# A change to a kernel

A Trainium2 kernel in raw Bass. Each change is traced through the code before it is run; then its result is given, and at the end why.

## The inputs

From the reference program:

~~~python
D_MODEL = 1024
BATCH = 1
SEQ = 1024
DEPTH = 1
DEC_BATCH = 8
DEC_SEQ = 16
PAST_LEN = 512
CHUNK = 64
MIX_W = D_MODEL // 2
N_BRANCH = 4
CONV_W = 4
EPS = 1e-6
S5_GROUP = 16
S5_GROUPS = MIX_W // S5_GROUP
S5_STATE = 64
GDN_HEADS = 4
GDN_DK = MIX_W // GDN_HEADS
GDN_DV = MIX_W // GDN_HEADS
LRU_BLOCKS = 8
LRU_BW = MIX_W // LRU_BLOCKS
LRU_C = 8.0
SSD_HEADS = 8
SSD_HEADDIM = MIX_W // SSD_HEADS
SSD_GROUPS = 2
SSD_STATE = 128
SSD_CONV_DIM = MIX_W + 2 * SSD_GROUPS * SSD_STATE
N_EXPERTS = 16
N_EXPERT_GROUPS = 4
EXPERTS_PER_GROUP = N_EXPERTS // N_EXPERT_GROUPS
TOP_K = 2
D_EXPERT = D_MODEL // 2
MOE_BLOCK = 128
IN_SPLITS = (MIX_W, 3 * MIX_W, MIX_W, GDN_HEADS, GDN_HEADS, MIX_W, MIX_W, MIX_W, SSD_CONV_DIM, SSD_HEADS, N_BRANCH * D_MODEL)
IN_COLS = sum(IN_SPLITS)
kernel_name = 'hybrid_streaming_encoder_step'
~~~

The reference program's inputs, by name, type and shape:

~~~text
x_prompt: float32 [1, 1024, 1024]
x_sample: float32 [8, 16, 1024]
c_prompt: float32 [1, 1024]
c_sample: float32 [8, 1024]
state_s5_re: float32 [1, 8, 32, 64]
state_s5_im: float32 [1, 8, 32, 64]
state_gdn: float32 [1, 8, 4, 128, 128]
cache_gdn_conv: float32 [1, 8, 3, 1536]
state_lru: float32 [1, 8, 512]
cache_lru_conv: float32 [1, 8, 3, 512]
state_ssd: float32 [1, 8, 8, 64, 128]
cache_ssd_conv: float32 [1, 8, 3, 1024]
norm_mix_w: float32 [1, 1024]
norm_moe_w: float32 [1, 1024]
norm_final_w: float32 [1024]
w_ada: float32 [1, 1024, 6144]
b_ada: float32 [1, 6144]
w_in: float32 [1, 1024, 9232]
s5_a_re: float32 [1, 32, 64]
s5_a_im: float32 [1, 32, 64]
s5_b_re: float32 [1, 32, 64, 16]
s5_b_im: float32 [1, 32, 64, 16]
s5_c_re: float32 [1, 32, 16, 64]
s5_c_im: float32 [1, 32, 16, 64]
s5_log_dt: float32 [1, 32]
s5_d: float32 [1, 512]
s5_w_glu: float32 [1, 512, 512]
gdn_conv_w: float32 [1, 4, 1536]
gdn_a_log: float32 [1, 4]
gdn_dt_bias: float32 [1, 4]
gdn_norm_w: float32 [1, 128]
lru_conv_w: float32 [1, 4, 512]
lru_conv_b: float32 [1, 512]
lru_w_a: float32 [1, 8, 64, 64]
lru_b_a: float32 [1, 512]
lru_w_x: float32 [1, 8, 64, 64]
lru_b_x: float32 [1, 512]
lru_lambda: float32 [1, 512]
ssd_conv_w: float32 [1, 4, 1024]
ssd_conv_b: float32 [1, 1024]
ssd_a_log: float32 [1, 8]
ssd_dt_bias: float32 [1, 8]
ssd_d: float32 [1, 8]
ssd_norm_w: float32 [1, 512]
w_branch: float32 [1, 4, 512, 1024]
w_out: float32 [1, 1024, 1024]
router_w: float32 [1024, 16]
router_bias: float32 [16]
moe_w_gate: float32 [1, 16, 1024, 512]
moe_w_up: float32 [1, 16, 1024, 512]
moe_w_down: float32 [1, 16, 512, 1024]
~~~

## The kernel

This version passes the check below. Parts that the changes do not touch are left out, as marked.

~~~python
import itertools
from contextlib import ExitStack
import numpy as np
import concourse.bass as bass
from concourse import mybir
F32 = mybir.dt.float32
ALU = mybir.AluOpType
ACT = mybir.ActivationFunctionType
AX = mybir.AxisListType
P = 128
D = 1024
KD = D // P
NP_TOK, NSEQ, SLEN = 1024, 8, 16
T = NP_TOK + NSEQ * SLEN
N3 = T // 3
NT = T // P
# ... lines 17 to 24 left out
EPS = 1e-6
# ... lines 26 to 120 left out
    after, slots = {}, {}
# ... lines 122 to 135 left out
ADA_EARLY = 4
# ... lines 137 to 154 left out
        last = c == NT - 1
# ... lines 156 to 177 left out
        last = c == NT - 1
# ... lines 179 to 201 left out
def build(nc, A):
    with ExitStack() as ctx:
# ... lines 204 to 211 left out
        cond = sb("cond", [P, 72])
# ... lines 213 to 229 left out
        W = [cut(0, 4096), cut(4096, 4096)]
        AW = [cut(at, 4096) for at in (0, 4096, 17408, 31232)]
        AWL = AW[2]
        HT = cut(8192, KD * T).rearrange("p (k t) -> p k t", k=KD)
# ... lines 234 to 238 left out
        def bank(b, n=512, w=1):
            return psum[:, 512 * b:512 * b + n]
        def pset(s):
            return psum[:, 1536 * s:1536 * (s + 1)].rearrange("p (b c) -> p b c", b=3)[:, :, 0:N3]
        def tri3(ap):
            return ap.rearrange("p (b c) -> p b c", b=3)
        def c_(name, a=0, n=None):
            o, w = CST[name]
            return cst[:, o + a:o + a + (w if n is None else n)]
        def v_(name, a=0, n=1):
            return vec[:, VEC[name][0] + a:VEC[name][0] + a + n]
        ident, ones = c_("ident"), c_("ones")
        mod3 = mod[:, :].rearrange("p (m s) -> p m s", s=9)
        amul3 = amul[:, :].rearrange("p (w m s) -> p w m s", w=2, s=9)
        def seqs(ap):
            return ap[:, NP_TOK:T].rearrange("p (b t) -> p b t", t=SLEN)
        s_const = sem("s_const"); s_rest = sem("s_rest"); s_x = [sem("s_x%d" % i) for i in range(4)]
        s_first = s_x[3]; o_fill = sem("o_fill"); o_free = sem("o_free"); o_x = sem("o_x"); o_sq = sem("o_sq"); o_acc = sem("o_acc")
        o_ss = sem("o_ss"); o_root = sem("o_root"); o_rs = sem("o_rs"); o_mul = sem("o_mul"); o_h = sem("o_h"); o_lg = sem("o_lg"); o_lgc = sem("o_lgc")
        s_w = [sem("s_w%d" % i) for i in range(2)]
        s_fill = [sem("s_fillA"), sem("s_fillB")]
        s_free = [sem("s_freeA"), sem("s_freeB")]
        s_dve = sem("s_dve"); s_act = sem("s_act")
        s_phase = sem("s_phase")
        s_slot = [sem("s_slot%d" % i) for i in range(4)]; s_awl = sem("s_awl")
        s_zero = sem("s_zero"); s_cond = sem("s_cond"); s_arow = sem("s_arow"); s_aev = sem("s_aev"); s_ada = sem("s_ada"); s_mod = sem("s_mod")
        n_xr = sem("n_xr")
        n_ha = sem("n_ha"); n_rows = sem("n_rows")
        s_sq = sem("s_sq"); s_sq_used = sem("s_sq_used"); s_h = sem("s_h"); s_recip = sem("s_recip")
# ... lines 268 to 301 left out
            def then(self, ins, s=None):
                s = self.own if s is None else s
                self.tell(ins, s)
                self.eng.wait_ge(s, self.n[s.name])
# ... lines 306 to 312 left out
        def wait_fill(eng, name, m):
            s, k = FILL[(name, m)]
            eng.wait_ge(s_fill[s], k + 1)
# ... lines 316 to 324 left out
        def load_pair(sp, a, i, h=0):
            slot = HALF[(a, i, h)][0]
            sp.dma_start(WH[slot], A[a][i // 2][:, 2048 * (i % 2):2048 * (i % 2 + 1)]).then_inc(s_slot[slot], 16)
# ... lines 328 to 330 left out
        def wait_pair(eng, a, i, h=0):
            slot, n = HALF[(a, i, h)]
            eng.wait_ge(s_slot[slot], 16 * (n + 1))
# ... lines 334 to 339 left out
        rs_a, rt_a = cut(tmp0 + 2 * T, T), cut(tmp0 + 3 * T, T)
        tq = tmp0 + 2 * (CW + 1)
        sq_g, rs_g, rt_g = [cut(tq, T), cut(tq + T, T)], cut(tq + 2 * T, T), cut(tq + 3 * T, T)
        acc_a = cut(tmp0 + 4 * T, T)
        adaE = [cut(tmp0 + 5 * T + 512 * i, 512) for i in range(4)]
# ... lines 345 to 477 left out
        def over(ap, n):
            return ap.unsqueeze(2).to_broadcast([ap.shape[0], ap.shape[1], n])
# ... lines 480 to 494 left out
        def pe_tile(pe, name, m, w, src, K):
# ... lines 496 to 504 left out
            last.then_inc(s_fill[s], 1)
        def root_place(f, i):
            return (3 * f + i) % GH, (3 * f + i) // GH
        def act_root(St, name, m, dst, scale, bias):
# ... lines 509 to 511 left out
            nc.scalar.activation(tri3(dst), pset(s), ACT.Sqrt, bias=bias, scale=scale).then_inc(s_free[s], 1)
# ... lines 513 to 515 left out
        def ada_rows(pe, b, w):
# ... lines 517 to 521 left out
            last.then_inc(s_arow, 1)
        def ada_cols(b, at, stage):
# ... lines 524 to 526 left out
            last.then_inc(s_ada, 1)
# ... lines 528 to 545 left out
        def dve_conv(V, n, d, dst, wname, wt, ntile, bias=None):
# ... lines 547 to 619 left out
        def act_blocks(act):
            act_gate(act, 0)
            act.wait_ge(u_add, 7 * len(UNITS))
            for b in range(len(BLOCKS)):
# ... lines 624 to 626 left out
                nc.scalar.activation(bP0[b % 2], block_bank(b, 0), ACT.Copy).then_inc(u_ev, 1)
# ... lines 628 to 670 left out
        def pe_units(pe, u0, u1):
# ... lines 672 to 679 left out
            for u in range(u0, u1):
                a, p, h = UNITS[u]
                n, i = VISIT[u], 7 * u
                lo, hi = HT[:, 0:4], HT[:, 4:8]
# ... lines 684 to 709 left out
        def unit_parts(u, c, src):
            a, p, h = UNITS[u]
            m, q = 2 * p + c // 2, 2 * h + c % 2
            if a in ("xbc", "xc"):
# ... lines 714 to 716 left out
                n = NP_TOK - 3 * NQ4
                return [(d[:, 3 + 3 * NQ4:3 + NP_TOK], src[:, 0:n]),
                        (cb_seq(d)[:, :, 3:3 + SLEN], src[:, n:NQ4].rearrange("p (b t) -> p b t", t=SLEN))]
# ... lines 720 to 724 left out
        def act_products(act, i0, i1):
            for i in range(i0, i1):
# ... lines 727 to 749 left out
                if j == 0 and h == 0 and a in ("xbc", "xc"):
                    for e in range(2):
                        d = cb_s[2 * (p % 2) + e] if a == "xbc" else cb_l[2 * p + e]
                        nc.scalar.activation(cb_seq(d)[:, :, 0:3],
                                             hist[:, 24 * (first + e):24 * (first + e + 1)].rearrange("p (b t) -> p b t", t=3), ACT.Copy)
                src = bank(6 + i % 2)[:, 0:NQ4]
                if j in (1, 2, 4, 5):
                    if u or j == 5:
                        act.wait_ge(u_add, 7 * u + {1: -1, 2: -3, 4: 0, 5: 2}[j])
                    nc.scalar.activation(partial(u)[{1: 0, 2: 1, 4: 2, 5: 0}[j]], src, ACT.Copy).then_inc(u_ev, 1)
# ... lines 760 to 763 left out
                for dst, x in unit_parts(u, c, src):
                    last = nc.scalar.activation(dst, x, ACT.Copy)
# ... lines 766 to 787 left out
        def dve_residual(V, u, i, m):
# ... lines 789 to 791 left out
            g = mod3[:, 16 + m, :]
# ... lines 793 to 797 left out
            w = NP_TOK - t0
            xs = x[:, w:].rearrange("p (b t) -> p b t", t=SLEN)
            t = res_tmp.rearrange("p (b t) -> p b t", t=SLEN)
            V.then(nc.vector.tensor_tensor(t, ps[:, w:].rearrange("p (b t) -> p b t", t=SLEN),
                                           over(g[:, 1:9], SLEN), ALU.mult))
            V.then(nc.vector.scalar_tensor_tensor(out=x[:, 0:w], in0=ps[:, 0:w], scalar=g[:, 0:1], in1=x[:, 0:w],
                                                  op0=ALU.mult, op1=ALU.add))
            V.eng.sem_inc(o_free, 1)
            V.then(nc.vector.tensor_tensor(xs, xs, t, ALU.add), o_x)
        NC7 = NT - 1
        def store_block(act, j):
            act.wait_ge(e_yd, j + 1)
            act.dma_start(y_rows[j * P:(j + 1) * P, :], yb[j % 2]).then_inc(e_st[j % 2], 16)
        @block.sync
        def _(sp):
# ... lines 813 to 821 stand in the diff
            sp.dma_start(W[0][:, 1024:4096], A["qkv"][0][:, 1024:4096]).then_inc(s_w[0], 16)
            sp.dma_start(cst[:, CST_FIRST:NCST], A["cst"][:, CST_FIRST:NCST]).then_inc(s_rest, 16)
            for dst, name in ((hist, "hist"), (wrows, "wrows"), (wrouter, "wrouter")):
                sp.dma_start(dst[:, :], A[name]).then_inc(s_rest, 16)
            sp.wait_ge(s_arow, 2)
            sp.dma_start(W[1], A["qkv"][1]).then_inc(s_w[1], 16)
            for t in range(LATE):
                sp.wait_ge(s_arow, ADA_EARLY + t if t else 3)
                sp.dma_start(AWL, A["ada"][ADA_EARLY + t]).then_inc(s_awl, 16)
                if t == 3:
                    wait_fill(sp, "qkv", 3)
                    sp.dma_start(W[0], A["qkv"][2]).then_inc(s_w[0], 16)
                if t == 6:
# ... lines 835 to 841 left out
            for u in range(LOOP_UNITS):
                if u == LOOP_UNITS - 1:
                    sp.wait_ge(c_ss, NC7)
                    sp.dma_start(A["gdn_p"], cS).then_inc(p_st, 16)
# ... lines 846 to 848 left out
                if u == 9:
                    sp.wait_ge(q_add, NC7 - 1)
                    sp.wait_ge(c_tok, NC7)
                    sp.dma_start(QKV[:, 8:12, 0:NP_TOK], A["gdn_state"][0].rearrange("p (j c) -> p j c", j=4)).then_inc(s_w[1], 16)
            sp.wait_ge(c_ss, NC7 + GH)
            sp.dma_start(A["gdn_s"].rearrange("p (j c) -> p j c", j=4), QKV[:, 8:12, 0:NP_TOK]).then_inc(s_pstate, 16)
# ... lines 855 to 863 left out
            for u in range(UNIT[("gate2", 0, 1)], UNIT[("xc", 0, 0)]):
                if u == UNIT[("gate3", 3, 1)] - 1:
                    sp.wait_ge(d_ss, NC7)
                    sp.dma_start(A["ssd_p"], dH).then_inc(s_pstate, 16)
                if u == UNIT[("gate3", 3, 1)]:
                    sp.wait_ge(s_pstate, 32)
                    sp.wait_ge(d_ss, NC7 + NSEQ)
                    sp.dma_start(A["ssd_s"], W[1]).then_inc(s_pstate, 16)
                    sp.dma_start(rows[:, 0:1024], A["lru_w"][0][:, 0:1024]).then_inc(s_rest, 16)
# ... lines 873 to 875 left out
                if u in state_load:
                    i = state_load[u]
                    after_unit(u)
                    sp.dma_start(WH[2 + i], A["ssd_state"][0][:, 2048 * i:2048 * (i + 1)]).then_inc(s_slot[2 + i], 16)
# ... lines 880 to 931 left out
            for i, (t0, w) in enumerate(SLICES):
                sp.dma_start(X[:, :, t0:t0 + w], A["xT"][:, :, t0:t0 + w]).then_inc(s_x[i], 16)
            for name, t in (("hist_out", hist_out), ("s5_out", s5_out), ("lru_out", lru_out)):
                sp.dma_start(A[name], t[:, :]).then_inc(s_out, 16)
            for c, t0 in enumerate(CHUNK_AT):
                sp.wait_ge(m_htok, 2 * c + 2)
                sp.dma_start(h_rows[t0:t0 + P, :], htok[c % 2]).then_inc(m_hst[c % 2], 16)
                if c == 3:
                    sp.wait_ge(o_fill, 3 * KD)
                    for at, done in ((0, e_wg), (4096, e_wu)):
                        for q in range(2):
                            a = at + 2048 * q
                            sp.dma_start(wset[0][:, a:a + 2048], A["moe"][0][:, a:a + 2048]).then_inc(done[q], 16)
# ... lines 945 to 947 left out
            def part_expert(j, i):
                e = sp.value_load(eint[:, 0, NST * i + j:NST * i + j + 1], min_val=0, max_val=NE - 1)
                return A["moe"][bass.ds(e, 1)].rearrange("a p c -> (a p) c")
# ... lines 951 to 971 left out
            sp.dma_start(gate_p, grow[0:1].to_broadcast([P, D])).then_inc(m_grow, 16)
            sp.wait_ge(m_route, ROUTE_TAB)
            now = None
            for j in range(NST + 1):
# ... lines 976 to 990 left out
                            sp.dma_start(wset[i][:, a:a + 2048], now[0][i][:, a:a + 2048], cond=(now[1][i] > 0)).then_inc(e_wd[q], 16)
                if j == 2:
                    sp.wait_ge(m_grow, 32)
                    for b in range(NSEQ):
                        sp.dma_start(gate_s[SLEN * b:SLEN * (b + 1)], grow[b + 1:b + 2].to_broadcast([SLEN, D])).then_inc(m_grow, 16)
                now = then
            for s, c in enumerate(CHUNKS):
                sp.wait_ge(f_e, s + 1)
                sp.wait_ge(f_w, s + 1)
                sp.dma_start(A["yT"][:, :, c * P:(c + 1) * P], hd(yg[s][1], 8)).then_inc(s_out, 16)
            sp.wait_ge(s_out, 16 * (3 + NT))
# ... lines 1002 to 1011 stand in the diff
                ada_rows(pe, (1, 2, 6, 1)[g], AW[g])
# ... lines 1013 to 1030 stand in the diff
                if ada:
                    pe.wait_ge(s_awl, 16 * (t + 1))
                    if t:
                        pe.wait_ge(s_mod, t)
                    if t == 5:
                        pe.wait_ge(s_zero, 2)
# ... lines 1037 to 1058 stand in the diff
                    if h == 0:
                        pe.wait_ge(s_mod, 5)
                    for n in range(3):
                        last = nc.tensor.matmul(bank(7)[32 * n:32 * n + 32, 0:N3], kpick[:, 4 - h:36 - h],
                                                sq_g[h % 2][:, n * N3:(n + 1) * N3], start=(h == 0), stop=(h == GH - 1))
                    last.then_inc(n_rows if h == GH - 1 else s_sq_used, 1)
                if m == 3:
                    pe.wait_ge(s_rest, 16 * 4)
                    wr = wrows[:, :].rearrange("p (k c) -> p k c", k=KD)
                    for k in range(KD):
                        for n in range(3):
                            last = nc.tensor.matmul(bank(6)[32 * n:32 * n + 16, 0:N3], wr[:, k, :],
                                                    HT[:, k, n * N3:(n + 1) * N3], start=(k == 0), stop=(k == KD - 1))
                    last.then_inc(n_rows, 1)
            signal_phase(pe)
            def spread(dst, r, t0):
                g = slice(r // 32 * 32, r // 32 * 32 + 32)
                return nc.tensor.matmul(dst, ident[g, r:r + 1].to_broadcast([32, P]), rows[g, t0:t0 + P], start=True, stop=True)
# ... lines 1077 to 1083 left out
            for c in range(NT):
# ... lines 1085 to 1095 left out
                for h in range(GH):
                    spread(bank(0)[:, hs[h]], h, t0)
                    spread(bank(1)[:, hs[h]], 76 + h, t0)
# ... lines 1099 to 1246 left out
            for n, a, b, terms in ((0, 0, N3, (4,)), (1, N3, 2 * N3, (4,)), (2, 2 * N3, NP_TOK, (4,)), (2, NP_TOK, T, (4, 8))):
# ... lines 1248 to 1251 left out
            last.then_inc(s_fill[s], 1)
            def spread_roots(f):
# ... lines 1254 to 1261 left out
                last.then_inc(s_fill[s], 1)
# ... lines 1263 to 1345 left out
            last.then_inc(s_fill[s], 1)
# ... lines 1347 to 1350 left out
            for m in range(4):
                pe.wait_ge(s_conv, 20 + m + 1)
                for w, name in ((0, "lru_r"), (1, "lru_i")):
# ... lines 1354 to 1358 left out
                    last.then_inc(s_fill[s], 1)
# ... lines 1360 to 1422 left out
            wo = [W[1 - g].rearrange("p (m k c) -> p m k c", m=4, k=KD) for g in range(2)]
# ... lines 1424 to 1440 left out
            def slice_norm(i):
                pe.wait_ge(o_acc, KD * (i + 2))
# ... lines 1443 to 1445 left out
                nc.tensor.matmul(bank(0 if i == 2 else 4)[:, 0:w], ones, oacc[i % 2][:, 0:w], start=True, stop=True).then_inc(o_ss, 1)
            wr = wrouter[:, :].rearrange("p (k c) -> p k c", k=KD)
            def slice_logits(i):
                t0, w = SLICES[i]
                pe.wait_ge(o_h, KD * (i + 1))
                for k in range(KD):
                    for c in range(w // P):
                        last = nc.tensor.matmul(bank(4)[32 * c:32 * c + 16, 0:P], wr[:, k, :],
                                                HT[:, k, t0 + P * c:t0 + P * (c + 1)], start=(k == 0), stop=(k == KD - 1))
# ... lines 1455 to 1459 left out
            def half_rows(i, h):
# ... lines 1461 to 1464 left out
                for k in range(4):
                    last = nc.tensor.transpose(bank(5 + u % 2)[:, P * k:P * (k + 1)], HT[:, 4 * (h % 2) + k, t0:t0 + P], ident)
# ... lines 1467 to 1507 left out
            nc.tensor.matmul(bank(1)[:, 0:144].rearrange("p (e c) -> p e c", e=NE), ones, by_expert, start=True, stop=True)
            nc.tensor.matmul(bank(0)[:, 0:144].rearrange("p (e c) -> p e c", e=NE), within, by_expert,
                             start=True, stop=True).then_inc(m_turn, 1)
            for c in range(NT):
                last = nc.tensor.matmul(bank(7)[0:16, 201:202], picked[:, 16 * c:16 * c + 16], ones[:, 0:1], start=(c == 0), stop=(c == NT - 1))
# ... lines 1513 to 1515 left out
            nc.tensor.matmul(bank(7)[0:16, 200:201], c_("before")[0:16], ecol[:, 1:2], start=True, stop=True).then_inc(m_turn, 1)
            x_rows(1, 2)
            pe.wait_ge(m_route, ROUTE_POS)
            nc.tensor.matmul(bank(7)[0:1, 256:256 + NB], ones[0:16, 0:1], cmpB[0:16, 0:NB],
# ... lines 1520 to 1581 left out
                    pe.wait_ge(f_e, s - 3)
                    pe.wait_ge(f_w, s - 3)
                for k in range(KD):
                    last = nc.tensor.matmul(bank(2 * (s % 4) + k // 4)[:, P * (k % 4):P * (k % 4 + 1)],
                                            yg[s][0][:, k * P:(k + 1) * P], fdg[s % 2], start=True, stop=True)
                last.then_inc(f_t, 1)
        @block.scalar
        def _(act):
            S = Steps(act, s_act)
            act.wait_ge(s_const, 16 * 3)
            act.wait_ge(s_zero, 1)
# ... lines 1593 to 1614 stand in the diff
                act_products(act, at, at + n)
                at += n
            act.wait_ge(s_rest, 16 * 4)
            for m in range(13):
                if m < 12:
                    act_conv_in(S, "qkv", m, m, cb_g)
                if m == 12:
                    take(4)
                if m:
                    act.wait_ge(s_conv, m)
                    S.then(nc.scalar.activation(QKV[:, m - 1, :], QKV[:, m - 1, :], ACT.Silu))
# ... lines 1626 to 1629 left out
                if 1 <= m <= LATE:
                    act.wait_ge(s_arow, ADA_EARLY + m)
                    nc.scalar.activation(adaL, bank(7 if m <= 5 else 6), ACT.Copy).then_inc(s_aev, 1)
                if m == 9:
                    act.wait_ge(n_rows, 5)
                    for n in range(3):
                        last = nc.scalar.activation(krt[:, n * N3:(n + 1) * N3], bank(7)[32 * n:32 * n + 32, 0:N3],
                                                    ACT.Sqrt, bias=c_("eps")[0:32])
                    last.then_inc(r_l, 1)
                if m == 5:
# ... lines 1640 to 1642 left out
                    S.then(nc.scalar.activation(lam, v_("lru_lambda", 0, 4), ACT.Abs))
                    nc.scalar.activation(rowt[1][0:16], rowt[1][0:16], ACT.Exp, scale=-1.0)
                    S.then(nc.scalar.activation(lam, lam, ACT.Exp, scale=-1.0))
                    nc.scalar.activation(rowt[1][0:16], rowt[1][0:16], ACT.Ln, bias=ones[0:16, 0:1]).then_inc(r_l, 1)
                    nc.scalar.activation(lam, lam, ACT.Ln, bias=ones[:, 0:1]).then_inc(k_act, 1)
# ... lines 1648 to 1655 left out
            for c in range(NT):
# ... lines 1657 to 1668 left out
                nc.scalar.activation(QKV[:, 4:8, c * P:(c + 1) * P], QKV[:, 0:4, c * P:(c + 1) * P], ACT.Square,
                                     scale=P * EPS ** 0.5)
                evict(c, "ops")
                for lv, steps in enumerate(STEPS[c], 1):
                    n = STAGE0[c] + lv - 1
                    if lv == SOLVE:
                        act.wait_ge(c_u, c + 1)
                        nc.scalar.activation(cU, bank(4), ACT.Copy).then_inc(c_us, 1)
                        evict(c, "right%d" % lv)
                        for i in range(steps):
                            act.wait_ge(c_d, 2 * (STEP0[c][lv - 1] + i + 1))
                            for h in (2, 3):
                                last = nc.scalar.activation(cU[32 * (i + 1):32 * (i + 2), h * P:(h + 1) * P],
                                                            bank(1 + i % 2)[32 * h:32 * h + 32, 0:P], ACT.Copy)
# ... lines 1683 to 1686 left out
                    for f in range(2):
                        act.wait_ge(c_t, 2 * n + 1 + f)
                        nc.scalar.activation(cXX[:, 512 * f:512 * f + 256], bank(3 + f)[:, 0:256], ACT.Copy).then_inc(c_xt, 1)
                    evict(c, "turn%d" % lv)
                    for f in range(2):
                        act.wait_ge(c_p, 2 * n + 1 + f)
                        nc.scalar.activation(cPS[:, 256 * f:256 * (f + 1)], bank(5 * f)[:, 0:256], ACT.Copy).then_inc(c_ps, 1)
                    evict(c, "right%d" % lv)
                    for i in range(steps):
                        if lv == SOLVE - 1 and not sample and i == 0:
                            for f in range(2):
                                act.wait_ge(c_t, 2 * n + 3 + f)
                                nc.scalar.activation(cLK0[:, 256 * f:256 * (f + 1)], bank(3 + f)[:, 0:256], ACT.Copy).then_inc(c_xt, 1)
# ... lines 1700 to 1702 left out
                if sample:
                    act.wait_ge(c_s, c + 1)
                    nc.scalar.activation(cPS, bank(2), ACT.Copy)
                    act.wait_ge(c_u, c + 1)
                    nc.scalar.activation(cU, bank(4), ACT.Copy).then_inc(c_us, 1)
# ... lines 1708 to 1744 left out
            for c in range(NT):
# ... lines 1746 to 1753 left out
                for tag in (["b%d" % b for b in range(NSEQ)] if c == NC7 else ["next"]):
# ... lines 1755 to 1766 left out
            nc.scalar.activation(s5("dt"), v_("s5_dt", 0, 16), ACT.Exp).then_inc(k_act, 1)
            act_mid(("norm", 0))
            act_root(S, "ssd_ss", 0, rt_s, 1.0 / MIX, c_("eps"))
# ... lines 1770 to 1778 left out
            for pair in range(2):
                for x in range(2):
# ... lines 1781 to 1784 left out
                    nc.scalar.activation(tri3(l_r[x]), pset(s), ACT.Sigmoid, bias=v_("lru_b_a", m)).then_inc(s_free[s], 1)
                    s = wait_fill(act, "lru_i", m)
                    nc.scalar.activation(tri3(l_i[x]), pset(s), ACT.Sigmoid, bias=v_("lru_b_x", m)).then_inc(s_free[s], 1)
                    take(1)
                for x in range(2):
                    m = 2 * pair + x
                    freed(act, "lru_r", m)
                    nc.scalar.activation(l_aa[x], l_r[x], ACT.Exp, scale=lruc[:, 4 + m:5 + m])
                    take(1)
                    nc.scalar.activation(l_r[x], l_r[x], ACT.Tanh, scale=lruc[:, m:m + 1]).then_inc(l_a, 1)
# ... lines 1795 to 1800 left out
                for x in range(2):
                    act.wait_ge(l_m, 2 * pair + x + 1)
                    nc.scalar.activation(l_r[x], l_r[x], ACT.Sqrt).then_inc(l_a, 1)
# ... lines 1804 to 1828 left out
            for i in range(4):
# ... lines 1830 to 1832 left out
                nc.scalar.activation(wb[:, 1024:2048], psum[:, 2048:3072], ACT.Copy).then_inc(a_wc, 1)
# ... lines 1834 to 1878 left out
            for m in range(4):
# ... lines 1880 to 1882 left out
                nc.scalar.activation(tri3(st[m % 2]), pset(s), ACT.Sigmoid).then_inc(s_free[s], 1)
            act_blocks(act)
            end_phase(act, 4)
            def act_squares(i, m0, m1):
                for m in range(m0, m1):
                    q = KD * i + m
                    act.wait_ge(o_x, q + 1)
                    if m == 0:
                        if i >= 2:
                            act.wait_ge(o_ss, i + 2)
                        dst = oacc[i % 2]
                    else:
                        if m >= 3:
                            act.wait_ge(o_acc, KD + q - 1)
                        elif i:
                            act.wait_ge(o_acc, KD * (i + 1))
# ... lines 1899 to 1901 left out
            def act_slice_root(i):
                act.wait_ge(o_ss, i + 4)
# ... lines 1904 to 1906 left out
                nc.scalar.activation(ort[:, 0:w], bank(0 if i == 2 else 4)[:, 0:w], ACT.Sqrt, bias=c_("eps"), scale=1.0 / D).then_inc(o_root, 1)
            def act_shift(i, k0, k1):
                t0, w = SLICES[i]
                w = w if i else NP_TOK - t0
                for k in range(k0, k1):
                    act.wait_ge(o_mul, KD * i + k + 1)
                    h = HT[:, k, t0:t0 + w]
                    nc.scalar.activation(h, h, ACT.Identity, bias=mod3[:, 24 + k, 0:1]).then_inc(o_h, 1)
            def act_logits(i):
# ... lines 1916 to 1919 left out
                nc.scalar.activation(olg[0:n, 0:P], bank(4)[0:n, 0:P], ACT.Copy).then_inc(o_lgc, 1)
            def act_half(i, h):
# ... lines 1922 to 1926 left out
                nc.scalar.activation(htok[c % 2][:, 512 * (h % 2):512 * (h % 2 + 1)], bank(5 + u % 2), ACT.Copy).then_inc(m_htok, 1)
# ... lines 1928 to 1964 left out
            nc.scalar.activation(gate_t, bank(5)[0:72, 0:P], ACT.Copy).then_inc(m_htok, 1)
            for v in range(2 * NT):
                c, u = v // 2, 2 * NT + 1 + v
                act.wait_ge(m_ht, u)
                nc.scalar.activation(X[:, 4 * (v % 2):4 * (v % 2) + 4, c * P:(c + 1) * P], hd(bank(5 + u % 2), 4),
                                     ACT.Copy).then_inc(m_htok, 1)
            def act_turned(j):
# ... lines 1972 to 1974 left out
                nc.scalar.activation(xT[j % 2], psum[:, 1024:2048], ACT.Copy).then_inc(e_xc, 1)
# ... lines 1976 to 2001 left out
            for s in range(NT + 2):
                if 1 <= s < NT + 1:
# ... lines 2004 to 2007 left out
                    nc.scalar.activation(fdg[i % 2], ident, ACT.Identity, scale=frs[:, i:i + 1]).then_inc(f_d, 1)
                if s >= 2:
                    i = s - 2
                    act.wait_ge(f_t, i + 1)
                    for k in range(4, KD):
                        last = nc.scalar.activation(yg[i][1][:, k * P:(k + 1) * P],
                                                    bank(2 * (i % 4) + 1)[:, P * (k - 4):P * (k - 3)],
                                                    ACT.Identity, scale=v_("norm_final", k))
                    last.then_inc(f_w, 1)
                if s < NT:
                    act.wait_ge(f_f, s + 1)
                    S.then(nc.scalar.activation(yg[s][1], yg[s][0], ACT.Square, accum_out=fss[:, s:s + 1]))
                    nc.scalar.activation(frt[:, s:s + 1], fss[:, s:s + 1], ACT.Sqrt, bias=c_("eps"),
                                         scale=1.0 / D).then_inc(o_root, 1)
        @block.gpsimd
        def _(pool):
            F = Steps(pool, u_sums)
            add = nc.gpsimd.tensor_tensor
            lo, hi = HT[:, 0:4], HT[:, 4:8]
# ... lines 2027 to 2059 left out
            pool.wait_ge(s_arow, ADA)
# ... lines 2061 to 2186 left out
        def _(dve):
            V = Steps(dve, s_dve)
            tt, ts, stt = nc.vector.tensor_tensor, nc.vector.tensor_scalar, nc.vector.scalar_tensor_tensor
            V.tell(nc.vector.memset(condp, 0.0), s_zero)
            dve.wait_ge(s_const, 16 * 3)
            dve.wait_ge(s_cond, 1)
            V.then(tt(fold, ident[:, 0:9], ident[:, 32:41], ALU.add))
            V.then(tt(fold, fold, ident[:, 64:73], ALU.add))
            V.then(tt(fold, fold, ident[:, 96:105], ALU.add))
            for k in range(KD):
                dve.wait_ge(o_sq, k + 1)
                if k:
                    V.then(tt(acc_a, acc_a, sq_a[k % 2], ALU.add), o_acc)
                else:
                    dve.sem_inc(o_acc, 1)
# ... lines 2202 to 2228 stand in the diff
            V.then(nc.vector.memset(kpick, 0.0))
            nc.vector.memset(kpick[:, 16:17], 1.0)
            V.then(nc.vector.memset(kpick[:, 32:33], 1.0))
            dve_cb_start(V, cb_g)
            for lv in (1, 4, 5):
                o = 2 if lv == 1 else 3 if lv == 4 else 6
                V.then(tt(c_("level", P * lv, P), c_("level", P * lv, P), c_("level", P * o, P), ALU.add))
            V.then(nc.vector.reduce_sum(half, c_("row").rearrange("p (j b) -> p b j", b=2), axis=AX.X))
            for m in range(12):
                if 2 <= m < 2 + LATE:
                    t = m - 2
                    dve.wait_ge(s_ada, ADA_EARLY + t + 1)
                    dve_mod(mod3, bank(7 if t < 5 else 6)[:, 0:36], 16 + 4 * t, 20 + 4 * t, s_mod)
                    if t == 5:
                        dve_amul(1, 32, "norm_moe")
                if m == 5:
                    dve.wait_ge(n_rows, 4)
                    for n in range(3):
                        last = nc.vector.tensor_copy(rowt[0][0:16, n * N3:(n + 1) * N3], bank(6)[32 * n:32 * n + 16, 0:N3])
                    V.then(last)
                    V.then(ts(rowt[0][0:16], rowt[0][0:16], v_("dtb")[0:16], None, ALU.add), s_zero)
                if m == 7:
# ... lines 2251 to 2253 left out
                    V.then(ts(rowt[1][0:16], rowt[1][0:16], nexpa, -1.0, ALU.mult, ALU.mult))
                    V.then(ts(lruc[:, 12:16], v_("lru_lambda", 0, 4), -1.0, 0.0, ALU.mult, ALU.max))
                    dve.wait_ge(k_act, 1)
                    V.then(tt(lruc[:, 12:16], lruc[:, 12:16], lruc[:, 8:12], ALU.add))
                    V.then(ts(lruc[:, 0:4], lruc[:, 12:16], 8.0, None, ALU.mult))
                    V.then(ts(lruc[:, 4:8], lruc[:, 12:16], -8.0, None, ALU.mult), k_dve)
                    dve.wait_ge(r_l, 2)
                    V.then(nc.vector.memset(rowt[0][0:16], 1.0))
                    V.then(nc.vector.memset(rowt[0][0:16, 0:NP_TOK:P], 0.0))
                    V.then(nc.vector.memset(rowt[0][0:16, NP_TOK:T:SLEN], 0.0))
# ... lines 2264 to 2275 left out
            def keys_apart(b):
                kz, ks = [x.rearrange("p h (j b t) -> p h j b t", j=4, b=2)[:, :, :, b]
                          for x in (hd(cKZ[b], 4), QKV[:, 4:8, NP_TOK:T])]
                V.then(nc.vector.tensor_copy(kz, ks))
            for c in range(NT):
# ... lines 2281 to 2284 left out
                V.then(tt(hd(cDT, 4), hd(bank(0), 4), over(colG[:, 0:4], P), ALU.subtract))
                V.then(tt(hd(cDT, 4), hd(cDT, 4), by(c_("neg_sample" if sample else "neg_prompt"), 4), ALU.add), c_diff)
# ... lines 2287 to 2294 left out
                if sample:
                    V.then(tt(hd(cUM[:, 0:512], 4), hd(cDT, 4), by(c_("last"), 4), ALU.mult))
# ... lines 2297 to 2300 left out
                V.then(tt(hd(cKE, 4), hd(bank(5), 4), over(colK[:, 0:4], P), ALU.mult), c_ke)
                V.then(tt(hd(cVB, 4), hd(bank(2), 4), over(colV, P), ALU.mult))
                mask = SAMPLE_MASK if sample else STAGE_MASK
                masked = lambda lv: tt(hd(cLK[lv % 2], 4), hd(cLT, 4), by(c_("level", P * mask[lv], P), 4), ALU.mult)
# ... lines 2305 to 2311 left out
                V.then(tt(XTALL, ident.unsqueeze(1).unsqueeze(1).to_broadcast([P, 2, 2, P]),
# ... lines 2313 to 2340 left out
                if not sample:
                    dve.wait_ge(c_s, c + 1)
                    V.then(tt(hd(cS, 4), hd(cS, 4), hd(cEG, 4)[:, :, P - 1:P].to_broadcast([P, 4, P]), ALU.mult))
# ... lines 2344 to 2348 left out
                else:
                    wait_load(dve, "gdn_state", 0)
                    dve.wait_ge(c_us, c + 1)
                    for h in range(GH):
                        V.then(tt(hd(cUM[:, 256 * (h % 2):256 * (h % 2 + 1)], 2), by(cU[:, h * P:(h + 1) * P], 2), over(half, P),
                                  ALU.mult), c_um)
                        old = STATE[:, :, :, h, :]
                        decay = cEG[:, h * P + SLEN - 1:(h + 1) * P:SLEN].rearrange("p (j b) -> p j b", b=2)
                        V.then(tt(old, old, decay.unsqueeze(3).to_broadcast([P, 4, 2, P]), ALU.mult))
# ... lines 2358 to 2365 left out
            for f in range(4):
                s = wait_fill(dve, "gdn_sp", f)
                for i in range(3):
                    h, n = root_place(f, i)
                    o = QKV[:, h, n * N3:(n + 1) * N3]
                    last = stt(out=o, in0=o, scalar=v_("gdn_norm"), in1=pset(s)[:, i, :], op0=ALU.mult, op1=ALU.mult)
# ... lines 2372 to 2377 left out
            for m in range(8):
                unit_done(dve, UNIT[("xbc", m // 2, 1)])
                dve_conv(V, m + 12, cb_s[2 * (m // 2 % 2) + m % 2], XBC[:, m, :], "ssd_conv", m, 8, bias=v_("ssd_conv_b", m))
            end_phase(dve, 3)
            V.then(nc.vector.memset(dH, 0.0))
            for c in range(NT):
# ... lines 2384 to 2387 left out
                V.then(tt(hd(dDT, 8), hd(psum[:, 0:1024], 8), over(colG[:, 4:12], P), ALU.subtract))
                V.then(tt(hd(dDT, 8), hd(dDT, 8), by(c_("neg_sample" if sample else "neg_prompt"), 8), ALU.add), c_diff)
                V.then(nc.vector.tensor_copy(dB, bank(4)[:, 0:256]))
                V.then(tt(hd(dXD, 8), hd(bank(5), 8), over(colG[:, 36:44], 64), ALU.mult))
                dve.wait_ge(c_exp, NT + c + 1)
                if sample:
                    for g in range(2):
                        V.then(tt(hd(dTMP, 4), hd(dDT[:, 512 * g:512 * (g + 1)], 4), by(c_("last"), 4), ALU.mult))
                        V.then(nc.vector.reduce_sum(colK[:, 4 * g:4 * g + 4], hd(dTMP, 4), axis=AX.X))
                    V.then(nc.vector.tensor_copy(hd(colL, 8), hd(dEG, 8)[:, :, SLEN - 1:P:SLEN]))
# ... lines 2398 to 2401 left out
                V.then(tt(hd(dXW, 8), hd(bank(5), 8), over(colW, 64), ALU.mult))
                if sample:
                    dve.wait_ge(c_tok, NT + 1)
                    V.then(tt(hd(dTMP, 8), hd(bank(0), 8), over(colE[:, 0:SH], 64), ALU.mult))
                d4 = dDT.rearrange("p (g h t) -> p g h t", g=2, h=4)
                e4 = dEG.rearrange("p (g h t) -> p g h t", g=2, h=4)
                V.then(tt(d4, d4, hd(bank(3)[:, 0:256], 2).unsqueeze(2).to_broadcast([P, 2, 4, P]), ALU.mult),
                       c_ops if sample else None)
                if not sample:
                    V.then(tt(e4, e4, XBC[:, 6:8, t0:t0 + P].unsqueeze(2).to_broadcast([P, 2, 4, P]), ALU.mult), c_ops)
                dve.wait_ge(c_o, NT + c + 1)
                for m in range(KM):
                    V.then(stt(out=XBC[:, m, t0:t0 + P], in0=XBC[:, m, t0:t0 + P], scalar=v_("ssd_d", m),
# ... lines 2415 to 2651 left out
            for i in range(3):
                dve.wait_ge(s_x[i], 32)
                w = SLICES[i][1]
                def square(m):
# ... lines 2656 to 2658 left out
                    else:
                        dve.sem_inc(o_acc, 1)
                        V.n[o_acc.name] = V.n.get(o_acc.name, 0) + 1
                for m in range(KD):
# ... lines 2663 to 2665 left out
                    if i == 1 and m == 1:
# ... lines 2667 to 2669 left out
                        hq = hs.rearrange("p k (b t) -> p k b t", t=SLEN)
# ... lines 2671 to 2794 left out
            dve.wait_ge(m_grow, 16 * (2 + NSEQ))
# ... lines 2796 to 2950 left out
~~~

## The check

Each version is built for the chip and then run in the instruction-level simulator with its race detector on. The run must end, and the outputs must be finite and agree with the reference within bounds. A version can fail by a data race, a semaphore race, a deadlock, NaN or inf, wrong values, a read of memory that it has not written, or a refusal by the build. The simulator fills memory that was never written with NaN and refuses most reads of bytes that still belong to an earlier tile.

## Change 1, to the kernel above

~~~diff
--- before.py
+++ after.py
@@ -813,9 +813,10 @@
             sp.dma_start(cond[:, :], A["cT"]).then_inc(s_const, 16)
             sp.dma_start(cst[:, 0:CST_FIRST], A["cst"][:, 0:CST_FIRST]).then_inc(s_const, 16)
             sp.dma_start(vec[:, :], A["vec"]).then_inc(s_const, 16)
+            sp.dma_start(AW[0], A["ada"][0]).then_inc(s_slot[0], 16)
             for i in range(4):
                 sp.dma_start(X[:, 2 * i:2 * i + 2, :], A["xT"][:, 2 * i:2 * i + 2, :]).then_inc(s_x[i], 16)
-            for g in range(ADA_EARLY):
+            for g in range(1, ADA_EARLY):
                 sp.dma_start(AW[g], A["ada"][g]).then_inc(s_slot[g], 16)
             sp.wait_ge(s_arow, 1)
             sp.dma_start(W[0][:, 0:1024], A["qkv"][0][:, 0:1024]).then_inc(s_first, 16)
@@ -1002,10 +1003,6 @@
         @block.tensor
         def _(pe):
             pe.wait_ge(s_const, 16 * 3)
-            pe.wait_ge(o_acc, KD)
-            for c in range(NT):
-                last = nc.tensor.matmul(bank(0)[:, c:c + 1], acc_a[:, P * c:P * (c + 1)], ones[:, 0:1], start=True, stop=True)
-            last.then_inc(o_ss, 3)
             pe.wait_ge(s_cond, 1)
             def early_rows(g):
                 pe.wait_ge(s_slot[g], 16)
@@ -1013,18 +1010,49 @@
             def early_cols(g):
                 pe.wait_ge(s_aev, g + 1)
                 ada_cols(7, 36 * g, adaE[g])
-            early_rows(0)
-            pe.wait_ge(s_h, 1)
-            for n in range(3):
+            def spread(n):
                 for j in range(3):
                     c = 3 * n + j
                     last = nc.tensor.matmul(bank(3 + n)[:, P * j:P * (j + 1)], rs_a[:, c:c + 1].to_broadcast([P, P]), ident,
                                             start=True, stop=True)
                 last.then_inc(n_rows, 1)
-            for g in range(1, ADA_EARLY):
-                early_rows(g)
-                early_cols(g - 1)
-            early_cols(ADA_EARLY - 1)
+            def first_tile(n, k0, k1):
+                for k in range(k0, k1):
+                    last = nc.tensor.matmul(pset(0)[:, n, :], W[0][:, 128 * k:128 * (k + 1)], HT[:, k, n * N3:(n + 1) * N3],
+                                            start=(k == 0), stop=(k == KD - 1))
+                return last
+            early_rows(0)
+            early_cols(0)
+            early_rows(1)
+            pe.wait_ge(o_acc, KD)
+            for c in range(NT):
+                last = nc.tensor.matmul(bank(0)[:, c:c + 1], acc_a[:, P * c:P * (c + 1)], ones[:, 0:1], start=True, stop=True)
+            last.then_inc(o_ss, 3)
+            early_cols(1)
+            pe.wait_ge(s_h, 1)
+            spread(0)
+            early_rows(2)
+            spread(1)
+            spread(2)
+            early_cols(2)
+            early_rows(3)
+            pe.wait_ge(s_first, 32)
+            pe.wait_ge(s_h, 2)
+            pe.wait_ge(n_ha, 1)
+            first_tile(0, 0, 4)
+            early_cols(3)
+            pe.wait_ge(s_h, 3)
+            pe.wait_ge(n_ha, 2)
+            first_tile(1, 0, 4)
+            pe.wait_ge(s_h, 4)
+            pe.wait_ge(n_ha, 3)
+            first_tile(0, 4, KD)
+            pe.wait_ge(s_h, 5)
+            pe.wait_ge(n_ha, 4)
+            first_tile(1, 4, KD)
+            pe.wait_ge(s_h, 6)
+            pe.wait_ge(n_ha, 5)
+            first_tile(2, 0, KD).then_inc(s_fill[0], 1)
             for m in range(12):
                 t = m - 2
                 ada = 0 <= t < LATE
@@ -1037,22 +1065,10 @@
                     ada_rows(pe, 7 if t < 5 else 6, AWL)
                 if m:
                     w = wait_load(pe, "qkv", m // 4).rearrange("p (m k c) -> p m k c", m=4, k=KD)
-                else:
-                    pe.wait_ge(s_first, 32)
-                    w = W[0].rearrange("p (m k c) -> p m k c", m=4, k=KD)
-                if m:
                     for _ in pe_tile(pe, "qkv", m, w[:, m % 4], HT, KD):
                         if ada:
                             pe.wait_ge(s_aev, ADA_EARLY + t + 1)
                             ada_cols(7 if t < 5 else 6, 0, adaL)
-                else:
-                    for n in range(3):
-                        pe.wait_ge(s_h, n + 2)
-                        pe.wait_ge(n_ha, n + 1)
-                        for k in range(KD):
-                            last = nc.tensor.matmul(pset(0)[:, n, :], w[:, 0, k, :], HT[:, k, n * N3:(n + 1) * N3],
-                                                    start=(k == 0), stop=(k == KD - 1))
-                    last.then_inc(s_fill[0], 1)
                 if 6 <= m < 6 + GH:
                     h = m - 6
                     pe.wait_ge(s_sq, h + 1)
@@ -1593,22 +1609,35 @@
             nc.scalar.activation(condp.rearrange("p (k s) -> p k s", k=KD)[:, :, 0:9],
                                  cond[:, :].rearrange("p (k s) -> p k s", k=KD), ACT.Silu).then_inc(s_cond, 1)
             S.then(nc.scalar.activation(nexpa, v_("alog")[0:16], ACT.Exp))
+            def early_copy(g):
+                act.wait_ge(s_arow, g + 1)
+                nc.scalar.activation(adaE[g], bank((1, 2, 6, 1)[g]), ACT.Copy).then_inc(s_aev, 1)
+            def act_modulate(n, ks):
+                for k in ks:
+                    h = HT[:, k, n * N3:min((n + 1) * N3, NP_TOK)]
+                    last = nc.scalar.activation(h, h, ACT.Identity, bias=mod3[:, k, 0:1], scale=amul3[:, 0, k, 0:1])
+                last.then_inc(n_ha, 1)
+            early_copy(0)
             for k in range(KD):
                 act.wait_ge(s_x[k // 2], 16)
                 if k >= 3:
                     act.wait_ge(o_acc, k - 1)
                 nc.scalar.activation(sq_a[k % 2] if k else acc_a, X[:, k, :], ACT.Square).then_inc(o_sq, 1)
+            nc.scalar.activation(rt_a[:, NT:NT + 1], c_("eps"), ACT.Sqrt)
+            early_copy(1)
             act.wait_ge(o_ss, 3)
             nc.scalar.activation(rt_a[:, 0:NT], bank(0)[:, 0:NT], ACT.Sqrt, bias=c_("eps"), scale=1.0 / D).then_inc(o_root, 3)
-            for g in range(ADA_EARLY):
-                act.wait_ge(s_arow, g + 1)
-                nc.scalar.activation(adaE[g], bank((1, 2, 6, 1)[g]), ACT.Copy).then_inc(s_aev, 1)
+            early_copy(2)
+            act.wait_ge(n_xr, 2)
+            act_modulate(0, (2, 3))
+            early_copy(3)
+            act.wait_ge(n_xr, 3)
+            act_modulate(1, (2, 3))
             act.wait_ge(n_xr, 4)
-            for n in range(3):
-                for k in range(5, KD):
-                    h = HT[:, k, n * N3:min((n + 1) * N3, NP_TOK)]
-                    last = nc.scalar.activation(h, h, ACT.Identity, bias=mod3[:, k, 0:1], scale=amul3[:, 0, k, 0:1])
-                last.then_inc(n_ha, 1)
+            act_modulate(0, (6, 7))
+            act_modulate(1, (6, 7))
+            act.wait_ge(n_xr, 5)
+            act_modulate(2, (0, 1, 2, 3, 4))
             at = 0
             def take(n):
                 nonlocal at
@@ -2202,27 +2231,40 @@
                     V.n[o_acc.name] = 1
             dve.wait_ge(o_root, 3)
             V.then(nc.vector.reciprocal(rs_a[:, 0:NT], rt_a[:, 0:NT]), s_h)
-            for n in range(3):
+            def dve_normed(n):
                 a = slice(n * N3, (n + 1) * N3)
                 dve.wait_ge(n_rows, n + 1)
                 V.then(tt(HT[:, :, a], X[:, :, a], by(bank(3 + n)[:, 0:N3], KD), ALU.mult), n_xr)
+            def dve_modulate(n, ks):
+                for k in ks:
+                    h = HT[:, k, n * N3:min((n + 1) * N3, NP_TOK)]
+                    last = ts(h, h, amul3[:, 0, k, 0:1], mod3[:, k, 0:1], ALU.mult, ALU.add)
+                V.then(last, s_h)
             def dve_mod(dst, ps, m0, m1, s=None):
                 V.then(tt(dst[:, m0:m1], ps.rearrange("p (m s) -> p m s", s=9), over(v_("b_ada", m0, m1 - m0), 9), ALU.add), s)
             def dve_amul(w, scale, nw, s=None):
                 V.then(ts(amul3[:, w], mod3[:, scale:scale + 8, :], 1.0, None, ALU.add))
                 V.then(tt(amul3[:, w], amul3[:, w], over(v_(nw, 0, 8), 9), ALU.mult), s)
-            dve.wait_ge(s_ada, ADA_EARLY)
-            dve_mod(mod3, bank(7)[:, 0:144], 0, 16)
-            dve_amul(0, 8, "norm_mix", n_xr)
+            def early_mod(m0, m1):
+                dve_mod(mod3, bank(7)[:, 9 * m0:9 * m1], m0, m1)
+                k0, k1 = max(m0, 8) - 8, m1 - 8
+                V.then(ts(amul3[:, 0, k0:k1], mod3[:, 8 + k0:8 + k1, :], 1.0, None, ALU.add))
+                V.then(tt(amul3[:, 0, k0:k1], amul3[:, 0, k0:k1], over(v_("norm_mix", k0, k1 - k0), 9), ALU.mult), n_xr)
+            dve_normed(0)
+            dve.wait_ge(s_ada, 3)
+            early_mod(0, 12)
+            dve_modulate(0, (0, 1))
+            dve_normed(1)
+            dve_modulate(1, (0, 1))
+            dve.wait_ge(s_ada, 4)
+            early_mod(12, 16)
+            dve_modulate(0, (4, 5))
+            dve_modulate(1, (4, 5))
+            dve_normed(2)
             hq = HT[:, :, NP_TOK:T].rearrange("p k (b t) -> p k b t", t=SLEN)
-            for n in range(3):
-                if n == 2:
-                    V.then(tt(hq, hq, amul3[:, 0, :, 1:9].unsqueeze(3).to_broadcast([P, KD, NSEQ, SLEN]), ALU.mult))
-                    V.then(tt(hq, hq, mod3[:, 0:8, 1:9].unsqueeze(3).to_broadcast([P, KD, NSEQ, SLEN]), ALU.add))
-                for k in range(5):
-                    h = HT[:, k, n * N3:min((n + 1) * N3, NP_TOK)]
-                    last = ts(h, h, amul3[:, 0, k, 0:1], mod3[:, k, 0:1], ALU.mult, ALU.add)
-                V.then(last, s_h)
+            V.then(tt(hq, hq, amul3[:, 0, :, 1:9].unsqueeze(3).to_broadcast([P, KD, NSEQ, SLEN]), ALU.mult))
+            V.then(tt(hq, hq, mod3[:, 0:8, 1:9].unsqueeze(3).to_broadcast([P, KD, NSEQ, SLEN]), ALU.add))
+            dve_modulate(2, (5, 6, 7))
             dve.wait_ge(s_rest, 16 * 4)
             V.then(nc.vector.memset(rows[:, :], 0.0))
             nc.vector.memset(rms_eps, EPS * EPS * P)
~~~

### Trace

1. The diff, hunk by hunk.
 - SP: the load of `AW[0]` on `s_slot[0]` moves ahead of the four X loads (`s_x[0..3]`). The later loop covers g = 1..3.
 - PE head: `wait_ge(o_acc, KD)` and the nine sum matmuls (bank 0, `o_ss`) move behind `early_rows(0)`, `early_cols(0)`, `early_rows(1)`. The new `spread` uses banks 3 to 5. `first_tile` uses `pset(0)`, banks 0 to 2, with waits on `s_h` and `n_ha`.
 - PE loop: the m = 0 branch goes.
 - ACT: `early_copy` is interleaved with squares, root and `act_modulate`; a Sqrt goes to `rt_a[:, NT:NT + 1]`.
 - DVE: modulation is split by m range and k, with new `n_xr` and `s_h` counts.

2. DVE counts. `n_xr`: `dve_normed(0)` 1, `early_mod(0,12)` 2, `dve_normed(1)` 3, `early_mod(12,16)` 4, `dve_normed(2)` 5. `s_h`: reciprocal 1, (0; 0,1) 2, (1; 0,1) 3, (0; 4,5) 4, (1; 4,5) 5, (2; 5,6,7) 6. The first `early_mod` has k0 = 0 and k1 = 4, and the second has 4 and 8. The shifts `mod3[:, 0:8]` are complete after the first.

3. ACT counts. At `n_xr` 2 it takes k = 2,3 of third 0, whose amul columns 0..3 exist. At 3 it takes third 1, at 4 k = 6,7 of both thirds, and at 5 k = 0..4 of third 2. `n_ha` runs 1..5. Third 2 spans columns 768 to 1024, while `hq` covers 1024 to 1152, so they do not overlap. Each k is modulated once per third.

4. Does the first matmul tile read unfinished HT? `first_tile(0,0,4)` waits `s_h` 2 and `n_ha` 1, covering k 0..3. `first_tile(1,0,4)` has 3 and 2. `first_tile(0,4,KD)` has 4 and 3, `first_tile(1,4,KD)` has 5 and 4, and third 2 has 6 and 5. The `hq` operations precede the sixth `s_h` increment through `V.then`. This closes.

5. PSUM banks. Row groups use banks 1, 2, 6, 1. `early_rows(3)` rewrites bank 1 after `early_cols(0)` waited for `s_aev` 1. `first_tile(1)` writes bank 1 after `early_cols(3)` waited for `s_aev` 4. Bank 0 was read by the root before `s_h` 1. The split groups of thirds 0 and 1 lie in banks 0 and 1, and the Trainium skill's PSUM page limits the `first_mm` clear to the bank written, so neither partial sum loses its bits.

6. Bank 7: can DVE read columns 0:108 while PE writes 108:144? The read happens in `early_mod(0,12)`, which ends in `n_xr` 2. ACT waits `n_xr` 2 before `early_copy(3)`, and PE waits `s_aev` 4 before `early_cols(3)`. The chain holds. The later read waits `s_ada` 4.

7. Cycle check. Rows 0 need `s_slot[0]` and `s_cond`; copy 0 needs `s_arow` 1; cols 0 need `s_aev` 1. The sums need `o_acc` 8, which needs the squares that follow copy 0. Copy 2 needs rows 2, which sit behind `spread(0)` and `s_h` 1, and that comes from the root before copy 2. DVE waits `s_ada` 3 with `n_rows` 1 behind it; cols 2 need only copy 2. Copy 3 waits for `n_xr` 2, which needs `s_ada` 3. No cycle appears.

8. The extra Sqrt writes column 9 of `rt_a`, a T-wide piece, while the root and reciprocal use columns 0..8. It reads `c_("eps")`, loaded under `s_const`. Legal and disjoint.

9. Memory under the early loads. `AW[0]` and `W[0]` are the same cut at 0. SP waits `s_arow` 1 before overwriting `W[0][:, 0:1024]`, and `s_arow` is attached to the last matmul of rows 0, so the bytes are safe. `W[1]` waits `s_arow` 2 and AWL waits 3.

10. The same SP wait had another effect. `s_first = s_x[3]`. The final X load does `.then_inc(s_x[i], 16)` at i = 3, and after `sp.wait_ge(s_arow, 1)` comes `sp.dma_start(W[0][:, 0:1024], ...).then_inc(s_first, 16)`. ACT at k = 6 and 7 does `act.wait_ge(s_x[k // 2], 16)`, that is `s_x[3]` at 16. Can the weight load's increments count towards that 16?

11. Before the change, `s_arow` 1 came from rows 0, behind `pe.wait_ge(o_acc, KD)`. `o_acc` 8 needs `o_sq` 8, which needs ACT's own wait on `s_x[3]` at k = 7. Thus the second increment of that semaphore could be issued only after the 16 was seen.

12. After the change, rows 0 wait only for `s_const`, `s_cond` and `s_slot[0]`. None depends on X. `AW[0]` is issued ahead of X, so rows 0 can finish with X's last pair in flight. SP issues AW[1..3] without waiting for X, passes `s_arow` 1, and issues the first weight piece on `s_x[3]`. Two DMAs then count on one semaphore while ACT waits for 16.

13. Does queue order close it? The skill's DMA page says two DMAs in flight sharing a semaphore let early engine completions of the later one fill the earlier count, and that completion is not FIFO per issuing engine. For example, 15 increments of X and one of W make 16 with part of X missing. PE's `s_first` 32 needs both and is sound; ACT's 16 is not. No other wait ahead of the ACT read of X[:, 6:8] covers X's last load. The suspicion stands.

14. The moved `o_acc` wait may also have ordered `fold`. DVE writes `fold` after `s_cond`, before `o_acc`. `early_cols(0)` now runs on `s_cond`, `s_slot[0]`, `s_arow` and `s_aev` 1, none following `fold`. The body of `ada_cols` is left out; if it reads `fold`, as the nine-column shape suggests, that is an unordered read. The printed lines do not show the operand.

15. Weighing. The tile, PSUM and modulation counts hold. The shared `s_x[3]` fault follows wholly from printed lines: the removed `o_acc` gate held the second increment behind ACT's wait at 16. The `fold` read is the close rival, as a data race, but rests on an unseen operand. The forecast is a semaphore race on `s_x[3]`.

Verdict before the run: it fails with a semaphore race (chance of passing: 6 in 100).

### Result

The version failed with a data race.

~~~text
RaceCondition: Single-core race (core 0)
READ(cond) without proper synchronization with prior op WRITE(cond) which is DVE instruction #4, but this READ is only synchronized with DVE instructions through #1.
Prior Instruction I-24799 : DVE TensorTensor wait:S[s_dve]>=2 out=[dt.float32@cond_set:[[72, 128], [1, 9]]] in=[dt.float32@cond_set:[[72, 128], [1, 9]], dt.float32@cst_set+96:[[1674, 128], [1, 9]]] op=AluOpType.add  update:S[s_dve]++1
Current Instruction I-8428 :  PE Matmult wait:S[s_aev]>=1 out=[dt.float32@psum_set+3584:[[4096, 128], [1, 9]]] in=[dt.float32@cond_set:[[72, 128], [1, 9]], dt.float32@arena_set+41600:[[46080, 128], [1, 128]]] start_tensor_calc=True stop_tensor_calc=True tile_size=(128, 128) tile_position=(0, 0) 
~~~

## Trying a fix

Step 14 already found this: the message's `cond` bytes are likely `fold`, DVE #4 is its third add, and PE, at `s_aev` 1, knows only #1. PE needs `s_dve` 3 before `early_cols(0)`. The `s_x[3]` fault of steps 10 to 13 is mended too, with an SP wait at 16.

~~~diff
--- before.py
+++ after.py
@@ -820,4 +820,5 @@
                 sp.dma_start(AW[g], A["ada"][g]).then_inc(s_slot[g], 16)
             sp.wait_ge(s_arow, 1)
+            sp.wait_ge(s_x[3], 16)
             sp.dma_start(W[0][:, 0:1024], A["qkv"][0][:, 0:1024]).then_inc(s_first, 16)
             sp.dma_start(W[0][:, 1024:4096], A["qkv"][0][:, 1024:4096]).then_inc(s_w[0], 16)
@@ -1023,4 +1024,5 @@
                 return last
             early_rows(0)
+            pe.wait_ge(s_dve, 3)
             early_cols(0)
             early_rows(1)
~~~

The three `fold` adds raise `s_dve` to 3 and need only `s_const` and `s_cond`, so PE's wait closes no cycle. Later `s_dve` increments follow the counted ones. SP's wait likewise puts the weight load's increments after X's 16, and that X load waits for nothing. No total changes. The remaining risk is another ordering that the moved `o_acc` gate gave to left-out lines. Chance of passing: 86 in 100.

The patched version passed the check.

The run confirms that, with `s_dve` 3 ahead of `early_cols(0)`, the `cond` read is ordered and no deadlock follows; the patched version was not run on a chip. The patch cures the fault and keeps the change's early PE order. The SP hunk, which no run tested alone, gives up the overlap of the first weight piece, and the loads behind it, with X's last pair. A semaphore of that piece's own, with PE waiting for it and for `s_x[3]` at 16, would be another mend; it was not run.

## Why change 1 failed

An engine's reads are ordered behind another engine's writes only through a semaphore raised after them. The skill's overview says engines run in parallel and synchronize only through semaphores. Before the change, `pe.wait_ge(o_acc, KD)` at PE's head gave that order: DVE's first `o_acc` increment, `dve.sem_inc(o_acc, 1)`, comes after the last `V.then` on `fold`. A chip could be harmed: PE could use unfinished fold values if DVE lags. How often is not run.

The trace in hindsight. Step 14 had the fault: "if it reads `fold`, as the nine-column shape suggests, that is an unordered read". Step 15 ranked it second because the operand was unseen. The printed lines do carry weight. `fold` sums four 9-column pieces of `ident` at spacing 32, and its adds are the only DVE work between the `s_cond` wait and the first `o_acc`. A selector of that shape fits a matmul giving nine columns. The read on the PE path deserved at least equal rank, and the forecast of a semaphore race named the wrong kind of failure.

Steps 10 to 13 named a second hazard, the shared `s_x[3]`. The patched version waits for its 16 on SP before the weight load, so those increments are ordered after the ones that ACT counts. Whether the checker would have reported it on its own is not run.

Step 9 named only the `s_arow` waits and did not note that the moved `o_acc` gate also lay behind them; step 11 supplied this.

To carry over. When a wait moves later on one engine, list what it used to order, also on engines that it reached only through other waits: writes, setup tables unrelated to its name included, reads of bytes that are written again, and increments of a shared semaphore. Each access that conflicts with another, and each increment that can fill an earlier count that a wait takes alone, needs another order if it no longer stands behind the wait.
